# Reordering the vector engine's key-rope, query-latent and weight-split steps in the MLA latent phase

A Trainium2 kernel in raw Bass, reviewed for correctness before it was run.

## The reference

~~~python
import math
import jax, jax.numpy as jnp
from jax import lax
import numpy as np
D_MODEL = 1024
BATCH = 1
SEQ = 512
DEPTH = 2
CHUNK = 64
N_MIXERS = 4
Q_BLOCK = 128
EPS = 1e-6
NEG_INF = -1e30
CONV_WIDTH = 3
MLA_HEADS = 16
MLA_Q_LORA = 256
MLA_KV_LORA = 256
MLA_NOPE = 64
MLA_ROPE = 32
MLA_V = 64
ROPE_THETA = 10000.0
GMLP_BLOCK = 128
GMLP_HALF = 2 * D_MODEL
GMLP_GROUPS = 8
GMLP_GC = GMLP_HALF // GMLP_GROUPS
SWA_WINDOW = 128
WIN_CHUNKS = SWA_WINDOW // CHUNK
WIN_KEYS = WIN_CHUNKS * CHUNK
SWA_Q_HEADS = 16
SWA_KV_HEADS = 4
SWA_GROUP = SWA_Q_HEADS // SWA_KV_HEADS
SWA_HD = 64
REL_BUCKETS = 32
REL_MAX_DIST = 128
FFN_HIDDEN = ((8 * D_MODEL + 3 * 256 - 1) // (3 * 256)) * 256
kernel_name = "hybrid_chunk_causal_interleaved_trunk"
def n_layers_of(m):
    return len(range(m, DEPTH, N_MIXERS))
def rms_norm(x, g):
    xf = x.astype(jnp.float32)
    y = xf * lax.rsqrt(jnp.mean(xf * xf, axis=-1, keepdims=True) + EPS)
    return (y * g.astype(jnp.float32)).astype(x.dtype)
def layer_norm(x, g, b):
    xf = x.astype(jnp.float32)
    mu = jnp.mean(xf, axis=-1, keepdims=True)
    xc = xf - mu
    y = xc * lax.rsqrt(jnp.mean(xc * xc, axis=-1, keepdims=True) + EPS)
    return (y * g.astype(jnp.float32) + b.astype(jnp.float32)).astype(x.dtype)
def rope_tables(seq, dim):
    inv = ROPE_THETA ** (-jnp.arange(0, dim, 2, dtype=jnp.float32) / dim)
    ang = jnp.arange(seq, dtype=jnp.float32)[:, None] * inv[None, :]
    return jnp.cos(ang), jnp.sin(ang)
def apply_rope(x, cos, sin):
    x1, x2 = jnp.split(x.astype(jnp.float32), 2, axis=-1)
    return jnp.concatenate([x1 * cos - x2 * sin, x2 * cos + x1 * sin], axis=-1).astype(x.dtype)
def t5_bucket(rel):
    half = REL_BUCKETS // 2
    max_exact = half // 2
    ret = jnp.where(rel > 0, half, 0)
    n = jnp.abs(rel)
    nf = jnp.maximum(n, 1).astype(jnp.float32)
    large = max_exact + (jnp.log(nf / max_exact) / math.log(REL_MAX_DIST / max_exact)
                         * (half - max_exact)).astype(jnp.int32)
    large = jnp.minimum(large, half - 1)
    return ret + jnp.where(n < max_exact, n, large)
def short_conv_mixer(h, w_in, conv_w, w_out):
    b_gate, c_gate, xt = jnp.split(h @ w_in, 3, axis=-1)
    z = c_gate * xt
    conv = lax.conv_general_dilated(
        z, conv_w[:, None, :], window_strides=(1,), padding=[(CONV_WIDTH - 1, 0)],
        dimension_numbers=('NWC', 'WIO', 'NWC'), feature_group_count=D_MODEL)
    return (b_gate * conv) @ w_out
def mla_mixer(h, w_dq, q_g, w_uq, w_dkv, kv_g, w_ukv, w_o):
    bsz, s, _ = h.shape
    cq = rms_norm(h @ w_dq, q_g)
    q = (cq @ w_uq).reshape(bsz, s, MLA_HEADS, MLA_NOPE + MLA_ROPE)
    q_nope, q_rope = q[..., :MLA_NOPE], q[..., MLA_NOPE:]
    ckv = h @ w_dkv
    c_kv = rms_norm(ckv[..., :MLA_KV_LORA], kv_g)
    kv = (c_kv @ w_ukv).reshape(bsz, s, MLA_HEADS, MLA_NOPE + MLA_V)
    k_nope, v = kv[..., :MLA_NOPE], kv[..., MLA_NOPE:]
    cos, sin = rope_tables(s, MLA_ROPE)
    q_rope = apply_rope(q_rope, cos[:, None, :], sin[:, None, :])
    k_rope = apply_rope(ckv[..., MLA_KV_LORA:], cos, sin)
    scale = (MLA_NOPE + MLA_ROPE) ** -0.5
    pos = jnp.arange(s)
    outs = []
    for j in range(s // Q_BLOCK):
        q0, q1 = j * Q_BLOCK, (j + 1) * Q_BLOCK
        kend = q1
        logits = (jnp.einsum('bqhd,bkhd->bhqk', q_nope[:, q0:q1], k_nope[:, :kend])
                  + jnp.einsum('bqhr,bkr->bhqk', q_rope[:, q0:q1], k_rope[:, :kend]))
        logits = logits.astype(jnp.float32) * scale
        mask = (pos[None, :kend] // CHUNK) <= (pos[q0:q1, None] // CHUNK)
        logits = jnp.where(mask[None, None], logits, NEG_INF)
        p = jax.nn.softmax(logits, axis=-1).astype(v.dtype)
        outs.append(jnp.einsum('bhqk,bkhd->bqhd', p, v[:, :kend]))
    o = jnp.concatenate(outs, axis=1).reshape(bsz, s, MLA_HEADS * MLA_V)
    return o @ w_o
def gmlp_mixer(h, w_in, ln_g, ln_b, w_s, b_s, w_out):
    bsz, s, _ = h.shape
    uv = jax.nn.gelu(h @ w_in)
    u, v = uv[..., :GMLP_HALF], uv[..., GMLP_HALF:]
    v = layer_norm(v, ln_g, ln_b)
    v = v.reshape(bsz, s // GMLP_BLOCK, GMLP_BLOCK, GMLP_GROUPS, GMLP_GC)
    t = jnp.arange(GMLP_BLOCK)
    mask = (t[None, :] // CHUNK) <= (t[:, None] // CHUNK)
    ws = jnp.where(mask[None], w_s, jnp.zeros_like(w_s))
    z = jnp.einsum('gts,bnsgc->bntgc', ws, v) + b_s.T[None, None, :, :, None]
    return (u * z.reshape(bsz, s, GMLP_HALF)) @ w_out
def window_keys(t):
    nc = t.shape[1]
    tp = jnp.concatenate([jnp.zeros_like(t[:, :WIN_CHUNKS - 1]), t], axis=1)
    return jnp.concatenate([tp[:, w:w + nc] for w in range(WIN_CHUNKS)], axis=2)
def swa_sink_mixer(h, w_qkv, sinks, w_o, rel_bias):
    bsz, s, _ = h.shape
    nc = s // CHUNK
    qkv = h @ w_qkv
    qw, kvw = SWA_Q_HEADS * SWA_HD, SWA_KV_HEADS * SWA_HD
    q = qkv[..., :qw].reshape(bsz, nc, CHUNK, SWA_KV_HEADS, SWA_GROUP, SWA_HD)
    k = qkv[..., qw:qw + kvw].reshape(bsz, nc, CHUNK, SWA_KV_HEADS, SWA_HD)
    v = qkv[..., qw + kvw:].reshape(bsz, nc, CHUNK, SWA_KV_HEADS, SWA_HD)
    kw, vw = window_keys(k), window_keys(v)
    logits = jnp.einsum('bcqhgd,bckhd->bchgqk', q, kw).astype(jnp.float32) * SWA_HD ** -0.5
    qi = jnp.arange(CHUNK)
    kj = jnp.arange(WIN_KEYS)
    rel = kj[None, :] - (WIN_CHUNKS - 1) * CHUNK - qi[:, None]
    bias = rel_bias[t5_bucket(rel)].astype(jnp.float32)
    bias = bias.transpose(2, 0, 1).reshape(SWA_KV_HEADS, SWA_GROUP, CHUNK, WIN_KEYS)
    logits = logits + bias[None, None]
    key_chunk = jnp.arange(nc)[:, None] - (WIN_CHUNKS - 1) + kj[None, :] // CHUNK
    valid = key_chunk >= 0
    logits = jnp.where(valid[None, :, None, None, None, :], logits, NEG_INF)
    sink = jnp.broadcast_to(
        sinks.astype(jnp.float32).reshape(SWA_KV_HEADS, SWA_GROUP)[None, None, :, :, None, None],
        logits.shape[:-1] + (1,))
    p = jax.nn.softmax(jnp.concatenate([logits, sink], axis=-1), axis=-1)[..., :-1]
    o = jnp.einsum('bchgqk,bckhd->bcqhgd', p.astype(vw.dtype), vw)
    return o.reshape(bsz, s, qw) @ w_o
def swiglu_ffn(h, w_gate, w_up, w_down):
    return (jax.nn.silu(h @ w_gate) * (h @ w_up)) @ w_down
def setup_inputs(seed: int = 0) -> dict:
    key = jax.random.key(seed)
    ks = iter(jax.random.split(key, 40))
    f32 = jnp.float32
    def w(shape, fan_in):
        return jax.random.normal(next(ks), shape, f32) * fan_in ** -0.5
    def gain(shape):
        return 1.0 + 0.05 * jax.random.normal(next(ks), shape, f32)
    na, nb, ncm, nd = (n_layers_of(m) for m in range(N_MIXERS))
    d = D_MODEL
    return {
        "x": jax.random.normal(next(ks), (BATCH, SEQ, d), f32),
        "norm_mix_g": gain((DEPTH, d)),
        "norm_ffn_g": gain((DEPTH, d)),
        "ffn_w_gate": w((DEPTH, d, FFN_HIDDEN), d),
        "ffn_w_up": w((DEPTH, d, FFN_HIDDEN), d),
        "ffn_w_down": w((DEPTH, FFN_HIDDEN, d), FFN_HIDDEN),
        "final_norm_g": gain((d,)),
        "rel_bias": 0.5 * jax.random.normal(next(ks), (REL_BUCKETS, SWA_Q_HEADS), f32),
        "conv_w_in": w((na, d, 3 * d), d),
        "conv_w": w((na, CONV_WIDTH, d), CONV_WIDTH),
        "conv_w_out": w((na, d, d), d),
        "mla_w_dq": w((nb, d, MLA_Q_LORA), d),
        "mla_q_norm_g": gain((nb, MLA_Q_LORA)),
        "mla_w_uq": w((nb, MLA_Q_LORA, MLA_HEADS * (MLA_NOPE + MLA_ROPE)), MLA_Q_LORA),
        "mla_w_dkv": w((nb, d, MLA_KV_LORA + MLA_ROPE), d),
        "mla_kv_norm_g": gain((nb, MLA_KV_LORA)),
        "mla_w_ukv": w((nb, MLA_KV_LORA, MLA_HEADS * (MLA_NOPE + MLA_V)), MLA_KV_LORA),
        "mla_w_o": w((nb, MLA_HEADS * MLA_V, d), MLA_HEADS * MLA_V),
        "gmlp_w_in": w((ncm, d, 2 * GMLP_HALF), d),
        "gmlp_ln_g": gain((ncm, GMLP_HALF)),
        "gmlp_ln_b": 0.02 * jax.random.normal(next(ks), (ncm, GMLP_HALF), f32),
        "gmlp_w_s": w((ncm, GMLP_GROUPS, GMLP_BLOCK, GMLP_BLOCK), GMLP_BLOCK),
        "gmlp_b_s": gain((ncm, GMLP_GROUPS, GMLP_BLOCK)),
        "gmlp_w_out": w((ncm, GMLP_HALF, d), GMLP_HALF),
        "swa_w_qkv": w((nd, d, (SWA_Q_HEADS + 2 * SWA_KV_HEADS) * SWA_HD), d),
        "swa_sinks": jax.random.normal(next(ks), (nd, SWA_Q_HEADS), f32),
        "swa_w_o": w((nd, SWA_Q_HEADS * SWA_HD, d), SWA_Q_HEADS * SWA_HD),
    }
def reference(x, norm_mix_g, norm_ffn_g, ffn_w_gate, ffn_w_up, ffn_w_down, final_norm_g,
              rel_bias, conv_w_in, conv_w, conv_w_out, mla_w_dq, mla_q_norm_g, mla_w_uq,
              mla_w_dkv, mla_kv_norm_g, mla_w_ukv, mla_w_o, gmlp_w_in, gmlp_ln_g, gmlp_ln_b,
              gmlp_w_s, gmlp_b_s, gmlp_w_out, swa_w_qkv, swa_sinks, swa_w_o):
    for i in range(DEPTH):
        m, j = i % N_MIXERS, i // N_MIXERS
        h = rms_norm(x, norm_mix_g[i])
        if m == 0:
            y = short_conv_mixer(h, conv_w_in[j], conv_w[j], conv_w_out[j])
        elif m == 1:
            y = mla_mixer(h, mla_w_dq[j], mla_q_norm_g[j], mla_w_uq[j], mla_w_dkv[j],
                          mla_kv_norm_g[j], mla_w_ukv[j], mla_w_o[j])
        elif m == 2:
            y = gmlp_mixer(h, gmlp_w_in[j], gmlp_ln_g[j], gmlp_ln_b[j], gmlp_w_s[j],
                           gmlp_b_s[j], gmlp_w_out[j])
        else:
            y = swa_sink_mixer(h, swa_w_qkv[j], swa_sinks[j], swa_w_o[j], rel_bias)
        x = x + y
        h = rms_norm(x, norm_ffn_g[i])
        x = x + swiglu_ffn(h, ffn_w_gate[i], ffn_w_up[i], ffn_w_down[i])
    return rms_norm(x, final_norm_g)
_drawn_inputs = setup_inputs
def setup_inputs(seed=0):
    import zlib
    import numpy as np
    out = dict(_drawn_inputs(seed))
    spreads = {}
    factors = {'mla_q_norm_g': 8.0, 'mla_kv_norm_g': 8.0}
    for name, (base, spread) in spreads.items():
        noise = np.random.default_rng([zlib.crc32(name.encode()), seed]).standard_normal(out[name].shape)
        drawn = base * np.exp(spread * noise) if base else spread * noise
        out[name] = __import__('jax').numpy.asarray(drawn.astype(out[name].dtype))
    for name, factor in factors.items():
        out[name] = (out[name] * factor).astype(out[name].dtype)
    return out
~~~

## The kernel before

This version passed the check below.

Parts that the change does not touch are left out, as marked.

~~~python
from contextlib import ExitStack
import concourse.bass as bass
from concourse import mybir
F32 = mybir.dt.float32
F32R = mybir.dt.float32r
ACT = mybir.ActivationFunctionType
ALU = mybir.AluOpType
ds = bass.ds
P = 128
EPS = 1e-6
X_BANK, X_BANKS = 3, 4
STAT_BANK = 7
OPS = 7
X_OF = [0, 1, 2, 3, 5, 4, 6]
def make_plan():
    shape = {
        "conv_in": (3, 8, [0, 1, 2], 3, [0, 1, 2]),
        "conv_out": (4, 2, [0, 1, 2, 3], 4, [0, 1, 2, 3]),
        "down0": (8, 4, [0, 1, 2, 3] * 2, 2, [0, 1]),
        "latent": (5, 1, [0, 1, 2, 3, 0], 5, [0, 1, 2, 3, 4]),
        "kv_up": (4, 1, [2, 3, 0, 1], 0, []),
        "q_up": (4, 1, [2, 3, 0, 1], 0, []),
# ... lines 23 to 53 left out
def trunk_kernel(nc, w, consts, out):
    x_dram = w["x"].rearrange("b s d -> (b s) d")
    out_dram = out.rearrange("b s d -> (b s) d")
    S, D = x_dram.shape
    F = w["ffn_w_gate"].shape[2]
    DC = D // P
    FC = F // P
    TB = S // P
    HEADS, NOPE, ROPE, VD = 16, 64, 32, 64
    QK = NOPE + ROPE
    HALF = ROPE // 2
    LORA = w["mla_w_dq"].shape[2]
    LC = LORA // P
    SCALE = float(QK) ** -0.5
    PAIRS = HEADS // 2
    GROUP = 4
    GROUPS = HEADS // GROUP
# ... lines 71 to 74 left out
    DOWN = [(sum(quarter[:q]), quarter[q]) for q in range(4)]
# ... lines 76 to 81 left out
    G_ROWS = at
    L_OFF = [P * j * (j + 1) // 2 for j in range(TB)]
    L_COLS = L_OFF[-1] + TB * P
    PT_OFF = {0: 0, 1: 512, 3: 896, 2: 1024}
    with ExitStack() as ctx:
        cursor = [0]
        ARENA = 207 * 1024
        arena = ctx.enter_context(nc.sbuf_tensor("arena", [P, ARENA // 4], F32))
# ... lines 90 to 116 left out
        _, TMP, TMP_END = place("tmp_region", [P, 3848], F32)
# ... lines 118 to 122 left out
        N = S // 2
# ... lines 124 to 147 left out
        LAT = DC
        FREE_HI, FREE_LO = HID + (LAT + 2 * LC) * S * 4, HL + (LAT + 2 * LC) * S * 4
# ... lines 150 to 170 left out
        ps = ctx.enter_context(nc.psum_tensor("ps", [P, 8, 512], F32))
        def sem(name):
            return ctx.enter_context(nc.semaphore(name))
# ... lines 174 to 222 left out
        def source(name, i, u):
# ... lines 224 to 228 left out
            if name.startswith("down"):
                c0, n = DOWN[u % 4]
                return downs[int(name[-1])][:, c0:c0 + n, ds(i * (2 * P) + (u // 4) * P, P)], n, P
            if name == "latent":
                m, c0, n = ((w_dkv, 0, P), (w_dkv, P, P), (w_dkv, LORA + ROPE - QK, QK), (w_dq, 0, P), (w_dq, P, P))[u]
                return m[:, :, c0:c0 + n], DC, n
# ... lines 235 to 267 left out
        def unit_hi(eng, name, i, u):
# ... lines 269 to 275 left out
            ins.then_inc(w_hi, 1)
        def unit_lo(eng, name, i, u):
            v, s, prev, nth = unit_numbers(name, i, u)
            _, n, width = source(name, i, u)
# ... lines 280 to 283 left out
            ins.then_inc(w_lo, 1)
        def prepare(eng, make, name, i, u):
            ub, n, slots, _, _ = shape[name]
            if isinstance(i, int):
# ... lines 288 to 329 left out
        X_POOL = DC - 3
        def squares_before(n):
            return X_POOL + (n - 1) * DC if n else 0
        ROOT = {0: 0, 1: 1, 2: 2, 3: 5, 4: 6}
        SQ_NEW = [X_POOL, X_POOL + 2 * DC - 1]
# ... lines 335 to 357 left out
        PAIRS_F = FC // 2
# ... lines 359 to 381 left out
        PART_SIZE, PART_DONE, USED_BEFORE = [1, 3, 1, 2], [1, 4, 5, 7], [1, 4, 6, 7]
        READY = [1, 4, 4, 4, 7, 5, 7]
# ... lines 384 to 440 left out
        def latents(pool):
            pool.wait_ge(w_used, U0["latent"])
            pool.dma_start(mask[:, :], consts[:, P:P + S]).then_inc(tables_in, 16)
            pool.dma_start(rope[:, :], consts[:, P + S:P + 2 * S]).then_inc(tables_in, 16)
# ... lines 445 to 514 left out
        def _(sc):
# ... lines 516 to 538 left out
            for m, to in zip(range(X_POOL, DC), (c_r, x_r, y)):
                nc.scalar.activation(to[:, :], xT[:, m, :], ACT.Square).then_inc(sq_other, 1)
            prepare(sc, unit_hi, "conv_in", 0, 0)
            norm_rows(sc, 0)
            prepare(sc, unit_hi, "conv_in", 0, 1)
            def conv_body(i, first=False):
                if not first:
                    prepare(sc, unit_hi, "conv_in", i, 0)
                    prepare(sc, unit_hi, "conv_in", i, 1)
                wait(sc, y_new, i + 1)
                nc.scalar.activation(chunk(hid_hi, i), y[:, :], ACT.Copy).then_inc(y_hi, 1)
                prepare(sc, unit_hi, "conv_in", i, 2)
            conv_body(0, first=True)
            with sc.Fori(1, DC - 1) as i:
# ... lines 553 to 638 left out
            def down0_body(i):
                for u in range(8):
                    if u % 4 == 3:
                        m = u // 4
                        gain_hi(2 * i + m, i * 2 + (T0["down0"] + m), "mix1")
                    prepare(sc, unit_hi, "down0", i, u)
            with sc.Fori(0, 3) as i:
                down0_body(i)
            down0_body(3)
            def square(k, c):
                sc.wait_ge(w_used, U0["latent"] + (LC + 1) * k + c + 1)
                if k:
                    sc.wait_ge(stat_done, 4)
# ... lines 652 to 665 left out
            for c in range(LC):
                square(0, c)
                prepare(sc, unit_hi, "latent", 0, c)
            prepare(sc, unit_hi, "latent", 0, 2)
            latent_rows(0)
            latent_hi(0, "kv_norm")
            square(1, 0)
            prepare(sc, unit_hi, "latent", 0, 3)
            square(1, 1)
            prepare(sc, unit_hi, "latent", 0, 4)
            def k_copy(n):
                sc.wait_ge(k_prod, n + 1)
# ... lines 678 to 689 left out
            for u in range(2):
                prepare(sc, unit_hi, "kv_up", 0, u)
            for n in range(4, PAIRS):
                k_copy(n)
            for u in range(2, 4):
                prepare(sc, unit_hi, "kv_up", 0, u)
            def exponentials(hd, n):
                par = hd % 2
# ... lines 698 to 731 left out
            def down1_body(i, last=False):
                for u in range(8):
                    if u % 4 == 3 and not (last and u == 7):
# ... lines 735 to 737 left out
                        nc.scalar.activation(o_chunk[:, u // 4, :], chunk(xT, m), ACT.Copy,
                                             scale=gain[:, ds(m + rows["final"], 1)]).then_inc(out_scaled, 1)
                    prepare(sc, unit_hi, "down1", i, u)
            down1_body(0)
            with sc.Fori(1, 3) as i:
# ... lines 743 to 759 left out
        def _(ve):
# ... lines 761 to 769 left out
            for m in range(DC):
# ... lines 771 to 774 left out
                if m in (0, 3, 6):
                    unit_lo(ve, *plan["home"][m // 3])
            for n, part in enumerate((x_r, y)):
                ve.wait_ge(sq_other, n + 2)
# ... lines 779 to 782 left out
            nc.vector.tensor_copy(gain[:, 2 * DC:G_ROWS], ps[:, STAT_BANK, 2 * DC:G_ROWS]).then_inc(gain_ready, 1)
            prepare(ve, unit_lo, "conv_in", 0, 0)
            ve.wait_ge(z_pad, 1)
            ve.wait_ge(gain_ready, 2)
            ve.wait_ge(inv_ready, 1)
            def conv_body(i, first=False):
# ... lines 789 to 791 left out
                nc.vector.tensor_tensor(c_r[:, :], ps[:, 0, :], inv[:, :], ALU.mult).then_inc(tile_free, 1)
                prepare(ve, unit_lo, "conv_in", i, int(first))
                wait(ve, w_used, unit + 2)
                nc.vector.tensor_tensor(x_r[:, :], ps[:, 1, :], inv[:, :], ALU.mult).then_inc(tile_free, 1)
# ... lines 796 to 806 left out
                if not first:
                    prepare(ve, unit_lo, "conv_in", i, 1)
                wait(ve, w_used, unit + 3)
                nc.vector.tensor_tensor(c_r[:, :], ps[:, 2, :], inv[:, :], ALU.mult).then_inc(tile_free, 1)
# ... lines 811 to 814 left out
                nc.vector.tensor_tensor(chunk(hid_lo, i), y[:, :], chunk(hid_hi, i).bitcast(F32),
                                        ALU.subtract).then_inc(y_lo, 1)
                prepare(ve, unit_lo, "conv_in", i, 2)
            conv_body(0, first=True)
            with ve.Fori(1, DC - 1) as i:
# ... lines 820 to 833 left out
            def scaled_residual(l, m, bank, used):
                wait(ve, w_used, used)
                nc.vector.tensor_tensor(res[:, :], ps[:, bank, :], inv[:, :], ALU.mult).then_inc(res_new, 1)
                wait(ve, res_new, m + (DC * l + 1))
                nc.vector.tensor_tensor(chunk(xT, m), res[:, :], chunk(xT, m), ALU.add).then_inc(tile_free, 1)
            def x_op_lo_of(l, c, step, first, last):
                ve.wait_ge(x_op_split, 12 * l + 3 * c + step + 1)
                nc.vector.tensor_tensor(x_op_lo[:, c, first:last, :], stage[:, first + 1:last + 1, :],
                                        x_op_hi[:, c, first:last, :].bitcast(F32), ALU.subtract).then_inc(x_op_done, 1)
            def out_body(name, i):
                l = int(name == "mla_out")
                for u in range(4):
                    m = 4 * i + u
                    c = m // 2
                    t0 = DC * 2 * l + 4 * c
                    def weights(m):
                        if 0 <= m < 4:
                            unit_lo(ve, name, 1, m)
                        elif m >= 4:
                            make_op_lo(ve, l, 0, 0, m - 4)
                    def add_square():
                        if m:
                            n0 = squares_before(2 * l + 1)
                            ve.wait_ge(sq_new, SQ_NEW[l] + m)
                            ve.wait_ge(sq_added, n0 + m)
                            nc.vector.tensor_tensor(sq_sum[:, :], sq_sum[:, :], sq[:, :], ALU.add).then_inc(sq_added, 1)
                    residual(m, u, U0[name] + m + 1)
                    weights(m - 1)
                    ve.wait_ge(xg_new, DC * l + m + 1)
                    if m % 2 == 0:
                        nc.vector.tensor_tensor(stage[:, 2, :], stage[:, 0, :], stage[:, 1, :],
                                                ALU.subtract).then_inc(t_new, 1)
                        if m == 4:
                            third_sum(l, 0, 0)
                            fourth_sum(l, 0, 0)
                        add_square()
                        x_op_lo_of(l, c, 0, 0, 2)
                    else:
                        ve.wait_ge(t_new, t0 + 1)
                        nc.vector.tensor_tensor(stage[:, 3, :], stage[:, 5, :], stage[:, 2, :],
                                                ALU.subtract).then_inc(t_new, 1)
                        nc.vector.tensor_tensor(stage[:, 4, :], stage[:, 5, :], stage[:, 0, :],
                                                ALU.subtract).then_inc(t_new, 1)
                        ve.wait_ge(t_new, t0 + 2)
                        nc.vector.tensor_tensor(stage[:, 7, :], stage[:, 6, :], stage[:, 3, :],
                                                ALU.subtract).then_inc(t_new, 1)
                        x_op_lo_of(l, c, 1, 2, 4)
                        add_square()
                        x_op_lo_of(l, c, 2, 4, 7)
                        if m == DC - 1:
                            weights(m)
            out_body("conv_out", 0)
            out_body("conv_out", 1)
            def ffn(l, n_inv):
                def hidden_lo(q):
                    ve.wait_ge(h_hi, FC * l + 2 * q + 2)
                    nc.vector.tensor_tensor(hid_lo[:, 2 * q:2 * q + 2, :], hid[:, 2 * q:2 * q + 2, :],
                                            hid_hi[:, 2 * q:2 * q + 2, :].bitcast(F32), ALU.subtract).then_inc(h_lo, 2)
                quarters = hid[:, :, :].rearrange("p c (h n) -> p (c h) n", h=2)
                def group(i, par, first=False, last=False):
                    g, op0 = group_no(l, i, par), op_no(l, i, par, 0)
                    nxt = None if last and par else after(l, i, par)
                    b0 = 4 * par
                    pair = hid[:, ds(i * 2, 2), :].rearrange("p a (h n) -> p (a h) n", h=2)
                    to = pair if par else gate
                    def weights(part):
                        if nxt is not None:
                            make_op_lo(ve, *nxt, part)
                        elif part < 3:
                            unit_lo(ve, f"down{l}", 0, part)
                    weights(0)
                    if nxt is not None:
                        third_sum(*nxt)
                        fourth_sum(*nxt)
                    else:
                        for q in range(3):
                            hidden_lo(q)
                    wait(ve, op_used, op0 + 5)
                    wait(ve, s1_done, g + 1)
                    halves = ps[:, b0 + 1, :].rearrange("p (h n) -> p h n", h=2)
                    twice = s1[:, :].unsqueeze(1).broadcast_to([P, 2, N])
                    if par and last:
                        u_2 = u2
                        nc.vector.tensor_tensor(pair[:, 3, :], halves[:, 0, :], s1[:, :], ALU.add)
                        nc.vector.tensor_tensor(u2, halves[:, 1, :], s1[:, :], ALU.add).then_inc(u2_done, 1)
                    elif par:
                        u_2 = quarters[:, ds(i * 4 + 4, 1), :].rearrange("p a n -> p (a n)")
                        nc.vector.tensor_tensor(quarters[:, ds(i * 4 + 3, 2), :], halves, twice, ALU.add).then_inc(u2_done, 1)
                    else:
                        u_2 = u2
                        wait(ve, h_new, i + PAIRS_F * l)
                        nc.vector.tensor_tensor(gate_u2[:, 3:5, :], halves, twice, ALU.add).then_inc(u2_done, 1)
                    weights(1)
                    wait(ve, u2_done, g + 1)
                    nc.vector.tensor_tensor(w_u3[:, :, :], ps[:, b0 + 2, :].rearrange("p (h n) -> p h n", h=2),
                                            u_2.unsqueeze(1).broadcast_to([P, 2, N]), ALU.add).then_inc(w_u3_done, 1)
                    if nxt is None:
                        for q in range(3, 6):
                            hidden_lo(q)
                    else:
                        weights(2)
                    wait(ve, op_used, op0 + 7)
                    wait(ve, w_u3_done, g + 1)
                    nc.vector.tensor_tensor(to[:, 2, :], ps[:, b0 + 3, N:S], w_u3[:, 0, :], ALU.add).then_inc(c12_done, 1)
                    nc.vector.tensor_tensor(to[:, 0:2, :], ps[:, b0 + 2:b0 + 4, 0:N],
                                            w_u3[:, 1, :].unsqueeze(1).broadcast_to([P, 2, N]),
                                            ALU.add).then_inc(set_read, 1)
                    weights(3)
                    if first and par == 0:
                        ve.wait_ge(inv_ready, n_inv + 1)
                    wait(ve, c12_done, g + 1)
                    wait(ve, set_read, g + 1)
                    if par:
                        wait(ve, act_done, i + (PAIRS_F * l + 1))
                        nc.vector.tensor_tensor(pair, pair, gate, ALU.mult).then_inc(h_new, 1)
                    else:
                        wide_gate = gate.rearrange("p (a h) n -> p a (h n)", a=2)
                        nc.vector.tensor_tensor(wide_gate, wide_gate, inv[:, :].unsqueeze(1).broadcast_to([P, 2, S]),
                                                ALU.mult).then_inc(gate_new, 1)
                for par in range(2):
                    group(0, par, first=True)
                with ve.Fori(1, PAIRS_F - 1) as i:
                    for par in range(2):
                        group(i, par)
                for par in range(2):
                    group(PAIRS_F - 1, par, last=True)
                hidden_lo(6)
                unit_lo(ve, f"down{l}", 0, 2)
                hidden_lo(7)
                hidden_lo(8)
                unit_lo(ve, f"down{l}", 0, 3)
                for q in range(9, PAIRS_F):
                    hidden_lo(q)
            ffn(0, 1)
            def down0_body(i):
                for u in range(8):
                    if u % 4 == 3:
                        t = u // 4
                        m = 2 * i + t
                        scaled_residual(0, m, t, i * 8 + (U0["down0"] + u + 1))
                        wait(ve, tile_free, i * 2 + (T0["down0"] + t + 1))
                        gain_lo(m, m + DC, "mix1")
                    prepare(ve, unit_lo, "down0", i, u)
            with ve.Fori(0, 3) as i:
                down0_body(i)
            down0_body(3)
            L0, B0 = U0["latent"], T0["latent"]
            def v_copy(n):
                if n % TB == TB - 1:
                    ve.wait_ge(w_used, U0["kv_up"] + 2 * (n // TB) + 2)
                else:
                    ve.wait_ge(v_prod, v_count(n))
                nc.vector.tensor_copy(v_nat[:, n % TB, (n // TB) * 512:(n // TB + 1) * 512],
                                      ps[:, 4 + n % 3, :]).then_inc(v_out, 1)
            def add_squares(k):
                ve.wait_ge(lat_sq, LC * (k + 1))
                nc.vector.tensor_tensor(lat_square[:, 0, :], lat_square[:, 0, :], lat_square[:, 1, :],
                                        ALU.add).then_inc(lat_added, 1)
            def latent_mean(k):
                ve.wait_ge(stat_done, 4 + k)
                nc.vector.scalar_tensor_tensor(lat_mean[:, :], ps[:, STAT_BANK, :], float(D // LORA), lat_eps[:, :], ALU.mult,
                                               ALU.add).then_inc(ms_done, 1)
            def c_q_out(c):
                ve.wait_ge(lat_sq, LC + c + 1)
                nc.vector.tensor_copy(c_q[:, c, :], ps[:, LC + 1 + c, :]).then_inc(tile_free, 1)
            def latent_lo(k, g):
                c_ = (c_kv, c_q)[k]
                for c in range(LC):
                    n = LC * k + c
                    ve.wait_ge(lat_hi, n + 1)
                    nc.vector.scalar_tensor_tensor(hid_lo[:, LAT + n, :], c_[:, c, :],
                                                   gain[:, rows[g] + c:rows[g] + c + 1],
                                                   hid_hi[:, LAT + n, :].bitcast(F32), ALU.mult,
                                                   ALU.subtract).then_inc(lat_lo, 1)
            ve.wait_ge(stat_done, 3)
            nc.vector.tensor_scalar(lat_eps[:, :], ps[:, STAT_BANK, :], EPS, EPS, ALU.add, ALU.mult).then_inc(lat_eps_done, 1)
            for c in range(LC):
                prepare(ve, unit_lo, "latent", 0, c)
            add_squares(0)
            latent_mean(0)
            ve.wait_ge(inv_ready, 4)
            for c in range(LC):
                nc.vector.tensor_tensor(c_kv[:, c, :], ps[:, c, :], inv_lat[:, :], ALU.mult).then_inc(lat_scaled, 1)
            prepare(ve, unit_lo, "latent", 0, LC)
            latent_lo(0, "kv_norm")
            ve.wait_ge(w_used, L0 + LC + 1)
            ve.wait_ge(tables_in, 32)
            nc.vector.tensor_tensor(k_rope[NOPE:QK, :], ps[NOPE:QK, 2, :], rope[NOPE:QK, :], ALU.mult).then_inc(rope_step, 1)
            nc.vector.tensor_tensor(rope_s[NOPE:QK, :], ps[QK:P, 2, :], rope[QK:P, :], ALU.mult).then_inc(tile_free, LC + 1)
            c_q_out(0)
            prepare(ve, unit_lo, "latent", 0, LC + 1)
            ve.wait_ge(rope_step, 1)
            ve.wait_ge(tile_free, B0 + LC + 1)
            nc.vector.tensor_tensor(k_rope[NOPE:QK, :], k_rope[NOPE:QK, :], rope_s[NOPE:QK, :], ALU.add).then_inc(rope_step, 1)
            add_squares(1)
            c_q_out(1)
            prepare(ve, unit_lo, "latent", 0, LC + 2)
            ve.wait_ge(rope_step, 2)
            nc.vector.tensor_tensor(k_rope[QK:P, :], k_rope[NOPE:QK, :], inv[NOPE:QK, :], ALU.mult).then_inc(k_rope_done, 1)
            ve.wait_ge(k_rope_done, 1)
            nc.vector.tensor_tensor(k_rope[NOPE:QK, :], k_rope[NOPE:QK, :], inv[NOPE:QK, :], ALU.mult).then_inc(k_rope_done, 1)
            latent_mean(1)
            v_copy(0)
            ve.wait_ge(inv_ready, 5)
            for c in range(LC):
                nc.vector.tensor_tensor(c_q[:, c, :], c_q[:, c, :], inv_lat[:, :], ALU.mult).then_inc(lat_scaled, 1)
            latent_lo(1, "q_norm")
            for n in range(1, TB):
                v_copy(n)
            for u in range(2):
                prepare(ve, unit_lo, "kv_up", 0, u)
            for n in range(2, 4):
                k_rope_part(nc.vector.tensor_copy, n).then_inc(k_rope_late, 1)
            for n in range(TB, 2 * TB):
                v_copy(n)
            def rotate(hd):
                if hd % GROUP == GROUP - 1:
                    ve.wait_ge(w_used, U0["q_up"] + hd // GROUP + 1)
                else:
                    ve.wait_ge(q_prod, q_count(hd))
                nc.vector.tensor_tensor(q_Ts[hd % 2][:, hd // 2, :], ps[:, 6 + hd % 2, :], rope[:, :],
                                        ALU.mult).then_inc(q_out, 1)
            def row_low(hd, ns=(0, 1, 2, 3)):
                par = hd % 2
                if hd >= 2 and 0 in ns:
                    ve.wait_ge(p_turned, 3 * (hd - 2) + 3)
                for n in ns:
                    j = (3, 1, 2, 0)[n]
                    W = (j + 1) * P
                    if n < 3:
                        ve.wait_ge(s_prod, 3 * hd + n + 1)
                    bank, col = {3: (0, 0), 1: (2, 0), 2: (1, 0), 0: (1, 384)}[j]
                    ins = nc.vector.tensor_tensor_reduce(
                        prob[:, par, L_OFF[j]:L_OFF[j] + W], ps[:, bank, col:col + W], mask[:, S - W:S],
                        -SCALE, 3.0e38, ALU.add, ALU.min, low[:, par, j:j + 1])
                    if n != 2:
                        ins.then_inc(s_read, 1)
            def factors(hd, ns=(0, 1)):
                par = hd % 2
                for n in ns:
                    js = ((3, 1), (2, 0))[n]
                    ve.wait_ge(exp_done, 2 * hd + n + 1)
                    if hd >= 2:
                        ve.wait_ge(p_ready, hd - 1)
                    two = slice(js[1], js[0] + 1, 2)
                    nc.vector.reciprocal(rec[:, par, two], sums[:, par, two]).then_inc(rec_done, 1)
            def back_copies(hd):
                if hd >= 2:
                    ve.wait_ge(pv_done, hd // 2)
                ve.wait_ge(p_turned, 3 * hd + 2)
                nc.vector.tensor_copy(prob_Ts[hd % 2][:, 0, 1024:1280], ps[:, 5, 0:256])
                ve.wait_ge(p_turned, 3 * hd + 3)
                nc.vector.tensor_copy(prob_Ts[hd % 2][:, 0, 512:1024], ps[:, 4, :]).then_inc(pt_back, 1)
            def head_out(pair):
                ve.wait_ge(o_hi, pair + 1)
                nc.vector.tensor_tensor(hid_lo[:, pair, :], ps[:, 6 + pair % 2, :], hid_hi[:, pair, :].bitcast(F32),
                                        ALU.subtract).then_inc(o_lo, 1)
            rotate(0)
            prepare(ve, unit_lo, "kv_up", 0, 2)
            rotate(1)
            rotate(2)
            prepare(ve, unit_lo, "kv_up", 0, 3)
            for hd in range(3, 8):
                rotate(hd)
            row_low(0)
            rotate(8)
            rotate(9)
            factors(0)
            rotate(10)
            row_low(1)
            rotate(11)
            factors(1)
            back_copies(0)
            rotate(12)
            rotate(13)
            for i in range(1, PAIRS):
                row_low(2 * i)
                if i == 1:
                    rotate(14)
                if i >= 2:
                    head_out(i - 2)
                back_copies(2 * i - 1)
                factors(2 * i, (0,))
                if i == 1:
                    rotate(15)
                row_low(2 * i + 1, (0,))
                factors(2 * i, (1,))
                row_low(2 * i + 1, (1, 2, 3))
                if 3 <= i < 7:
                    unit_lo(ve, "mla_out", 0, i - 3)
                factors(2 * i + 1)
                back_copies(2 * i)
            head_out(PAIRS - 2)
            back_copies(HEADS - 1)
            head_out(PAIRS - 1)
            out_body("mla_out", 0)
            out_body("mla_out", 1)
            ffn(1, 5)
            def copy_out(m, bank):
                wait(ve, out_turned, m + 1)
                nc.vector.tensor_copy(o_nat[:, :, ds(m * P, P)],
                                      ps[:, bank, :].rearrange("p (t f) -> p t f", t=TB)).then_inc(out_nat, 1)
            def down1_body(i, first=False, last=False):
                for u in range(8):
                    if u == 2 and not first:
                        copy_out(2 * i - 1, 5)
                    if u == 6:
                        copy_out(2 * i, 4)
                    if u % 4 == 3 and not (last and u == 7):
                        scaled_residual(1, 2 * i + u // 4, u // 4, i * 8 + (U0["down1"] + u + 1))
                    prepare(ve, unit_lo, "down1", i, u)
            down1_body(0, first=True)
            with ve.Fori(1, 3) as i:
                down1_body(i)
            down1_body(3, last=True)
            for half in range(2):
                tok = slice(half * S // 2, (half + 1) * S // 2)
                ve.wait_ge(half_done, half + 1)
                nc.vector.tensor_tensor(res[:, tok], ps[:, 1 + half, 0:S // 2], inv[:, tok], ALU.mult).then_inc(res_new, 1)
                ve.wait_ge(res_new, 2 * DC + half)
                nc.vector.tensor_tensor(xT[:, DC - 1, tok], res[:, tok], xT[:, DC - 1, tok], ALU.add).then_inc(x_last, 1)
                ve.wait_ge(x_last, half + 1)
                nc.vector.tensor_tensor(h[:, tok], xT[:, DC - 1, tok], xT[:, DC - 1, tok], ALU.mult).then_inc(sq_last, 1)
                ve.wait_ge(out_turned, DC + half)
                two = slice(2 * half, 2 * half + 2)
                nc.vector.tensor_copy(o_nat[:, two, (DC - 1) * P:DC * P],
                                      ps[:, 5, tok].rearrange("p (t f) -> p t f", t=2)).then_inc(out_nat, 1)
                ve.wait_ge(root_done, 1 + half)
                nc.vector.reciprocal(inv_c[:, two], root_c[:, two]).then_inc(inv_done, 1)
                ve.wait_ge(inv_done, 1 + half)
                ve.wait_ge(out_nat, DC + half)
                t = 2 * half
                nc.vector.tensor_scalar(o_nat[:, t, :], o_nat[:, t, :], inv_c[:, t:t + 1], None, ALU.mult).then_inc(out_final[0], 1)
        @block.tensor
        def _(pe):
            def turn_x(m):
                if m % 2 == 0:
                    pe.wait_ge(x_in[m // 2], 16)
                if m >= X_BANKS:
                    pe.wait_ge(x_copied, m - X_BANKS + 1)
                for t in range(TB):
                    ins = nc.tensor.transpose(ps[:, X_BANK + m % X_BANKS, t * P:(t + 1) * P],
                                              x_nat[:, t, m * P:(m + 1) * P], ident)
                ins.then_inc(x_turned, 1)
            def turn_gains(n):
                nc.tensor.transpose(ps[:, STAT_BANK, 0:n], gain_rows[0:n, :], ident[0:n, 0:n]).then_inc(gain_turned, 1)
            def keep_warm(n):
                for _ in range(n):
                    nc.tensor.matmul(ps[:, 2, 0:P], mean[:, :], mean[:, :], start=True, stop=True)
            pe.wait_ge(mean_set, 1)
            keep_warm(5)
            pe.wait_ge(ident_in, 16)
            pe.wait_ge(mix_in, 16)
            turn_gains(2 * DC)
            keep_warm(4)
            for m in range(X_BANKS):
                turn_x(m)
                if m == 1:
                    keep_warm(3)
            def wide_phase(name, ready, ready0, norm=None):
                first_two(name, ready, ready0, norm)
                for u in range(2, shape[name][0]):
                    chunk_products(name, 0, u, every, ready, ready0)
                later_bodies(name, ready, ready0)
            def later_bodies(name, ready, ready0):
                with pe.Fori(1, shape[name][1]) as i:
                    for u in range(shape[name][0]):
                        chunk_products(name, i, u, every, ready, ready0)
            def down_tile(name, i, t, turn=None):
                l = int(name[-1])
                for q in range(4):
                    u = 4 * t + q
                    v, s, _, _ = unit_numbers(name, i, u)
                    if q == 0:
                        tile_wait(pe, name, i, t)
                    wait(pe, w_lo, v + 1)
                    c0, n = DOWN[q]
                    for k in range(n):
                        c = c0 + k
                        if isinstance(i, int) and i == 0 and t == 0:
                            pe.wait_ge(h_lo, l * FC + c + 1)
                        col = slice(k * P, k * P + P)
                        ins = product(ps[:, t, :], wgt_hi[:, s, col], wgt_lo[:, s, col], hid_hi[:, c, :],
                                      hid_lo[:, c, :], c == 0, c == FC - 1)
                    ins.then_inc(w_used, 1)
                    if q == 1 and turn is not None:
                        turn()
            chunk_products("conv_in", 0, 0, every[:2], x_lo, 0)
            turn_x(4)
            turn_x(5)
            chunk_products("conv_in", 0, 0, every[2:4], x_lo, 0)
            turn_x(6)
            chunk_products("conv_in", 0, 1, every[:4], x_lo, 0)
            turn_x(7)
            for k in every[4:]:
                chunk_products("conv_in", 0, 0, [k], x_lo, 0)
                chunk_products("conv_in", 0, 1, [k], x_lo, 0)
# ... lines 1231 to 1290 left out
            def latent_statistic(k):
                pe.wait_ge(lat_added, k + 1)
                pe.wait_ge(inv_ready, 3 + k)
                mean_rows([lat_square[:, 0, :]])
            first_two("latent", x_lo, DC, norm=2)
            chunk_products("latent", 0, 2, every, x_lo, DC)
            latent_statistic(0)
            chunk_products("latent", 0, 3, every[:3], x_lo, DC)
            chunk_products("latent", 0, 3, every[3:], x_lo, DC)
            chunk_products("latent", 0, 4, every, x_lo, DC)
            def lat(part, n):
                return part[:, LAT + n, :]
# ... lines 1303 to 1314 left out
            def logits(hd):
                pe.wait_ge(q_out, hd + 1)
                for n, js in enumerate(((3,), (1,), (2, 0))):
                    if hd:
                        pe.wait_ge(s_read, 3 * (hd - 1) + n + 1)
                    for j in js:
                        W = (j + 1) * P
# ... lines 1322 to 1326 left out
            for half in range(2):
                units = [U0["kv_up"] + 2 * half + n for n in range(2)]
                slot = plan["slots"][units[0]]
                for pair in range(4):
# ... lines 1331 to 1334 left out
                    elif n_k == 2:
                        pe.wait_ge(tile_free, T0["latent"] + LC + 1)
                    elif n_k == 3:
                        pe.wait_ge(tile_free, T0["latent"] + LC + 2)
                    elif n_k >= 4:
                        pe.wait_ge(k_out, n_k - 3)
# ... lines 1341 to 1351 left out
                for b in range(TB):
                    if n_v >= 3:
                        pe.wait_ge(v_out, n_v - 2)
                    if n_v == 0:
                        pe.wait_ge(tile_free, T0["latent"] + 5)
                        pe.wait_ge(lat_sq, 2 * LC)
                    tok = slice(b * P, (b + 1) * P)
# ... lines 1359 to 1487 left out
_INS = ["x", "norm_mix_g", "norm_ffn_g", "ffn_w_gate", "ffn_w_up", "ffn_w_down", "final_norm_g", "conv_w_in",
# ... lines 1489 to 1503 left out
def kernel(**inputs):
# ... lines 1505 to 1509 left out
    for name in _INS:
        a = np.ascontiguousarray(inputs[name])
        arrays[f"in_{name}"] = a
        args[name] = nc.dram_tensor(f"in_{name}", a.shape, mybir.dt.from_np(a.dtype), kind="ExternalInput").ap()
# ... lines 1514 to 1516 left out
    consts = nc.dram_tensor("constants", table.shape, F32, kind="ExternalInput").ap()
    out = nc.dram_tensor("out", shape, F32, kind="ExternalOutput").ap()
# ... lines 1519 to 1522 left out
~~~

## The change

The change reorders the vector engine's work at the end of the MLA latent phase. The two multiplies that scale the rotated key rows by `inv` now come straight after `add_squares(1)`, so `k_rope_done` is raised earlier for the key copies that need it. The evacuation of the second query-latent tile and the low-half splits of the next two weight units follow them, ahead of `latent_mean(1)` and `v_copy(0)`.

~~~diff
--- before.py
+++ after.py
@@ -1025,14 +1025,16 @@
             ve.wait_ge(rope_step, 1)
             ve.wait_ge(tile_free, B0 + LC + 1)
             nc.vector.tensor_tensor(k_rope[NOPE:QK, :], k_rope[NOPE:QK, :], rope_s[NOPE:QK, :], ALU.add).then_inc(rope_step, 1)
             add_squares(1)
-            c_q_out(1)
-            prepare(ve, unit_lo, "latent", 0, LC + 2)
             ve.wait_ge(rope_step, 2)
             nc.vector.tensor_tensor(k_rope[QK:P, :], k_rope[NOPE:QK, :], inv[NOPE:QK, :], ALU.mult).then_inc(k_rope_done, 1)
             ve.wait_ge(k_rope_done, 1)
             nc.vector.tensor_tensor(k_rope[NOPE:QK, :], k_rope[NOPE:QK, :], inv[NOPE:QK, :], ALU.mult).then_inc(k_rope_done, 1)
+            c_q_out(1)
+            prepare(ve, unit_lo, "latent", 0, LC + 2)
+            c_q_out(1)
+            prepare(ve, unit_lo, "latent", 0, LC + 2)
             latent_mean(1)
             v_copy(0)
             ve.wait_ge(inv_ready, 5)
             for c in range(LC):
~~~

## The check

The check is the build for the chip, then a run in the instruction-level simulator with its race detector on. The run must end, and the outputs must be finite and agree with the reference within bounds. The ways it can end:

A. it passes
B. a data race: two accesses to the same memory (SBUF, PSUM or DRAM) that nothing orders, a PSUM bank conflict among them
C. a semaphore race: a wait that different increments can meet, or an increment or clear that is not ordered with a wait and can change what the wait sees
D. deadlock or hang: instructions wait on each other for ever, whether the build finds the cycle, the simulator stops, or the run times out
E. NaN or inf turns up in an output or on the way
F. wrong values: finite, but they differ from the reference by more than the check allows
G. a read of memory that was never written or still holds another tile's data, or an access out of bounds
H. the build refuses the kernel: no space, an operand or instruction that the hardware rules do not allow, or a check of the builder such as low-precision accumulation
I. the chip stops the program with an error

## The review, before the run

The diff does not only move two lines. It removes one pair, `c_q_out(1)` with `prepare(ve, unit_lo, "latent", 0, LC + 2)`, and adds that pair twice. Both calls raise counting semaphores, so the counts come first.

**tile_free.** Let B0 be `T0["latent"]`, with LC = 2. The `rope_s` multiply adds LC + 1, giving B0+3. `c_q_out(0)` gives B0+4. The first `c_q_out(1)` gives B0+5, and the second gives B0+6. The plan allots five tiles to `latent`, so every later `tile_free` wait can be met one tile early.

**PSUM bank 4.** `c_q_out(1)` reads `ps[:, LC + 1 + c, :]`, which is bank 4. `v_copy(0)` reads `ps[:, 4 + n % 3, :]`, also bank 4, so the first V product is written there. The tensor engine's guards before that product are `pe.wait_ge(tile_free, T0["latent"] + 5)` and `pe.wait_ge(lat_sq, 2 * LC)`.
- The first copy meets the first guard. The second guard was already met, because `c_q_out(1)` itself waits for `lat_sq` 4.
- The second copy therefore reads bank 4 after the bank has been given away. It waits only on `lat_sq`, and no visible wait makes the tensor engine hold the V product for it.
- In time they are close. The tensor engine has four K products to run, while the vector engine has weight splits between the two copies. Luck in timing is not an order.
- The Trainium skill's PSUM page says a TensorE write and a VectorE read of one bank and quadrant at once is a collision that returns wrong data. If V lands first, `c_q[:, 1, :]` holds V values.

**w_lo and the weight slot.** The body of `unit_lo` is partly hidden, but it ends in `ins.then_inc(w_lo, 1)`. The second call prepares the same units, so it should rewrite the same low slots.
- After the first call the tensor engine's `w_lo` waits for those units can pass, so these waits do not order the rewrite against its reads.
- If the staging buffer is released on `w_lo`, the second split may also read it while the next load overwrites it.
- The surplus is permanent. Later waits such as `wait(pe, w_lo, v + 1)` in `down_tile` pass two units early, so PE may read `wgt_lo` while the vector engine is still writing it.

**The moved rope steps.** These are safe.
- `rope_step` 2 is raised by the in-place add, which already stands ahead of `add_squares(1)`.
- The copy into `k_rope[QK:P]` still precedes the in-place multiply, with `k_rope_done` 1 between them.
- `k_rope_done` still ends at 2.

**c_q.** The in-place scaling waits for `inv_ready` 5, which follows from `latent_mean(1)`. Both copies come earlier in the vector queue, so the scaling is not undone by a late copy.

**Deadlock.** None found. Every visible wait involved is `ge`, and surplus increments only release waits sooner. The delayed first `c_q_out(1)` depends on `lat_sq` and the rope chain. Neither needs B0+5.

**Semaphore race.** The visible increments of `tile_free` and `w_lo` all come from the vector queue in order. The counts are wrong but deterministic.

**Shapes, dtypes, space.** Every instruction is an existing one repeated, so the build should not refuse it. Nothing unwritten is read and no new NaN source appears.

**Numerics.** A second copy of unchanged data would be harmless. Values change only if two unordered accesses run in the wrong order, and the race detector should report that before the output comparison.

Least trust: the second `c_q_out(1)` against the first V product in bank 4, followed by the repeated `unit_lo`.

Chances: A 3%, B 85%, C 4%, D 2%, E 1%, F 3%, G 1%, H 0.5%, I 0.5%.

Forecast: B.

## The result

The version failed with a data race.

~~~text
RaceCondition: Single-core race (core 0)
WRITE(c_q_98) without proper synchronization with prior op WRITE(c_q_98) which is DVE instruction #495, but this WRITE is only synchronized with DVE instructions through #493.
Prior Instruction I-2741 : DVE TensorCopy wait:S[lat_sq]>=4 out=[dt.float32@c_q_98_set+512:[[1024, 128], [1, 512]]] in=[dt.float32@ps_set+2048:[[4096, 128], [1, 512]]]  update:S[tile_free]++1
Current Instruction I-2749 : DVE TensorCopy wait:S[lat_sq]>=4 out=[dt.float32@c_q_98_set+512:[[1024, 128], [1, 512]]] in=[dt.float32@ps_set+2048:[[4096, 128], [1, 512]]]  update:S[tile_free]++1
~~~

## The repair

A later version passed the same check. Against the failing version:

~~~diff
--- before.py
+++ after.py
@@ -1026,20 +1026,18 @@
             ve.wait_ge(tile_free, B0 + LC + 1)
             nc.vector.tensor_tensor(k_rope[NOPE:QK, :], k_rope[NOPE:QK, :], rope_s[NOPE:QK, :], ALU.add).then_inc(rope_step, 1)
             add_squares(1)
             ve.wait_ge(rope_step, 2)
             nc.vector.tensor_tensor(k_rope[QK:P, :], k_rope[NOPE:QK, :], inv[NOPE:QK, :], ALU.mult).then_inc(k_rope_done, 1)
             ve.wait_ge(k_rope_done, 1)
             nc.vector.tensor_tensor(k_rope[NOPE:QK, :], k_rope[NOPE:QK, :], inv[NOPE:QK, :], ALU.mult).then_inc(k_rope_done, 1)
             c_q_out(1)
             prepare(ve, unit_lo, "latent", 0, LC + 2)
-            c_q_out(1)
-            prepare(ve, unit_lo, "latent", 0, LC + 2)
             latent_mean(1)
             v_copy(0)
             ve.wait_ge(inv_ready, 5)
             for c in range(LC):
                 nc.vector.tensor_tensor(c_q[:, c, :], c_q[:, c, :], inv_lat[:, :], ALU.mult).then_inc(lat_scaled, 1)
             latent_lo(1, "q_norm")
             for n in range(1, TB):
                 v_copy(n)
             for u in range(2):
~~~

## Why

**The fault.** The change moved the two `inv` multiplies ahead of this pair of calls, and then listed the pair twice:

`c_q_out(1)`
`prepare(ve, unit_lo, "latent", 0, LC + 2)`

Each `c_q_out(1)` waits with `ve.wait_ge(lat_sq, LC + c + 1)`, which is 2 + 1 + 1 = 4. It then copies `ps[:, LC + 1 + c, :]`, bank 4, into `c_q[:, c, :]`.

Both instructions in the message match this. Each carries `wait:S[lat_sq]>=4`. The input offset 2048 is 4 × 512 fp32 elements, which is bank 4. The output offset 512 is `c_q[:, 1, :]`. Each also carries `update:S[tile_free]++1`. The message therefore names the same line executed twice.

**Why the tool objects.** Two writes to the same bytes need an order, and the tool does not accept the vector queue alone as one. The only wait on the second copy is `lat_sq` at 4. The first copy had already needed that value, and neither copy increments that semaphore, so meeting it again proves nothing about the first copy. The message says the second write is synchronized only through DVE instruction #493, while the first copy is #495.

The visible code suggests what #493 is, if the numbers count compute instructions in order. Before #495 stands the in-place multiply on `k_rope[NOPE:QK, :]`, which would be #494. Before that stands the multiply into `k_rope[QK:P, :]`, which would be #493. `ve.wait_ge(k_rope_done, 1)` waits on exactly that one. No visible vector wait between that one and the second copy covers #494 or #495. The weight splits between the copies have waits in lines left out, and by the message none of them reaches #495.

The first copy does raise `tile_free`, to B0 + 5. The vector engine's last visible wait on it before the second copy is `B0 + LC + 1`, which is B0 + 3, and that wait stands before the first copy.

**The repair.** It deletes the second `c_q_out(1)` and the second `prepare(ve, unit_lo, "latent", 0, LC + 2)`.
- Deleting the copy removes the reported write, so no pair is left to order. That is a cure, not a silenced check.
- It also takes back the surplus `tile_free` increment and the late read of bank 4.
- Deleting the `prepare` takes back, as far as the visible lines show, the surplus `w_lo` increments and the second splits of the same units.

The moved multiplies stay where the failing version put them, and the repaired version passes. The move has nothing to do with the fault.

Adding only a wait for `tile_free` at B0 + 5 before the second copy would order the reported pair. It would leave the surplus counts and the unguarded read of bank 4 (not run).

**Not settled.** The output shows one race only. Whether the second copy also races with the first V product in bank 4 is likely from the code but was not reported. The run also does not show whether any value came out wrong.

## On a chip

The reported write pair alone would probably do little, since both copies carry the same bytes as long as bank 4 is unchanged; this rests on the code and was not run. The duplicated lines could do real harm: the first copy lets the tensor engine write V into bank 4 while the second still reads it, and the Trainium skill's PSUM page says such a collision raises an error and returns wrong data. By the counts, the extra `w_lo` increments could also let later products read a low-half slot two units early.

## The review in hindsight

The review chose the right letter. What decided it was reading the diff as one pair removed and the same pair added twice, then counting `tile_free` to B0+6 and the surplus on `w_lo`.

Its account differs from the report in one place. It gave least trust to "the second `c_q_out(1)` against the first V product in bank 4", a conflict between engines, while the tool stopped at the two copies against each other on one engine.

Under **c_q** the review wrote "Both copies come earlier in the vector queue". It used that for the later scaling and never asked what orders the first copy against the second. Under numerics it added that "A second copy of unchanged data would be harmless", which speaks of values and not of order.

The code shows that queue position is not treated as enough. `ve.wait_ge(k_rope_done, 1)` stands between two consecutive vector multiplies, and `wait(ve, res_new, m + (DC * l + 1))` between a vector multiply and the add that reads its result. Listing the waits between the two copies would have found only `lat_sq` at 4 in the visible lines, with the hidden waits of `prepare` left open. The bank 4 and `w_lo` suspicions were neither confirmed nor refuted by the run.

## What to carry to other kernels

When a change moves a block, compare removed lines with added lines and check that each moved call appears exactly once, above all a call that increments a counting semaphore. For two writes to one buffer on the vector engine, look for a wait between them that cannot be met before the first write is done, or an explicit drain. A wait that was already met before the first write does not order the two, and this race detector did not accept queue order in its place.
